# A change to a kernel

A Trainium2 kernel in Tile. Each change is traced through the code before it is run; then its result is given, and at the end why.

## The inputs

From the reference program:

~~~python
D_MODEL = 1024
BATCH = 1
SEQ = 256
DEPTH = 1
HEAD_DIM = 64
RET_W = 3 * D_MODEL // 8
RET_HEADS = RET_W // HEAD_DIM
HGRN_W = 3 * D_MODEL // 8
HGRN_HEADS = HGRN_W // HEAD_DIM
HGRN_DK = HEAD_DIM
GLA_W = D_MODEL // 4
GLA_HEADS = GLA_W // HEAD_DIM
GLA_DK = HEAD_DIM // 2
GLA_QK = GLA_HEADS * GLA_DK
GLA_GATE_RANK = 16
GLA_TAU = 16.0
D_MIX = RET_W + HGRN_W + GLA_W
CHUNK = 64
ROPE_BASE = 10000.0
EPS = 1e-6
F_MIN = 1e-30
N_GROUPS = 4
EXPERTS_PER_GROUP = 8
N_EXPERTS = N_GROUPS * EXPERTS_PER_GROUP
TOP_K_INNER = 2
D_EXPERT = D_MODEL // 4
N_MOD = 6
IN_PROJ_SIZES = (RET_W,) * 4 + (HGRN_W,) * 4 + (GLA_QK, GLA_QK, GLA_W, GLA_W, GLA_GATE_RANK)
IN_PROJ_DIM = sum(IN_PROJ_SIZES)
DEPTH_2 = 2
SSM_EXPAND = 2
SSM_D_INNER = SSM_EXPAND * D_MODEL
SSM_HEAD_DIM = 64
SSM_HEADS = SSM_D_INNER // SSM_HEAD_DIM
SSM_GROUPS = 4
SSM_STATE = 128
SSM_CONV = 4
SSM_CHUNK = 128
SSM_CONV_DIM = SSM_D_INNER + 2 * SSM_GROUPS * SSM_STATE
ATT_HEAD_DIM = 64
REL_BUCKETS = 32
def setup_inputs(seed=0):
    out = dict(first_inputs(seed))
    for name, value in second_inputs(seed + 1).items():
        if name != "x":
            out[name + "_2"] = value
    return out
def setup_inputs(seed=0):
    import zlib
    import numpy as np
    out = dict(_drawn_inputs(seed))
    spreads = {}
    factors = {'norm_mix': 4.782,
     'norm_ffn': 4.519,
     'ret_norm': 6.799,
     'hgrn_norm': 8.0,
     'gla_wa2': 3.099,
     'gla_ba': 6.058,
     'gla_norm': 8.0,
     'router_group_b': 8.0,
     'router_expert_b': 6.1,
     'norm_mix_g_2': 2.903,
     'norm_ffn_g_2': 3.069,
     'hy_conv_b_2': 8.0,
     'hy_d_skip_2': 32.8,
     'hy_ssm_norm_g_2': 4.72,
     'rel_table_2': 8.0,
     'cv_b_pw1_2': 8.0,
     'cv_b_dw_2': 8.0,
     'cv_ln_g_2': 5.306,
     'cv_ln_b_2': 31.939,
     'cv_b_pw2_2': 23.661}
    for name, (base, spread) in spreads.items():
        noise = np.random.default_rng([zlib.crc32(name.encode()), seed]).standard_normal(out[name].shape)
        drawn = base * np.exp(spread * noise) if base else spread * noise
        out[name] = jnp.asarray(drawn.astype(out[name].dtype))
    for name, factor in factors.items():
        out[name] = (out[name] * factor).astype(out[name].dtype)
    return out
~~~

## The kernel

This version passes the check below. Parts that the changes do not touch are left out, as marked.

~~~python
import math
from collections import deque
from contextlib import ExitStack
from itertools import chain, product, zip_longest
import numpy as np
import concourse.bass as bass
import concourse.tile as tile
from concourse import mybir
FT = mybir.dt.float32
FR = mybir.dt.float32r
I32 = mybir.dt.int32
AF = mybir.ActivationFunctionType
OP = mybir.AluOpType
# ... lines 14 to 99 left out
class Weights:
# ... lines 101 to 116 left out
    def add(self, key, srcs, shape, units=(), pool="a"):
# ... lines 118 to 160 left out
    def pump_units(self, upto=None, engine=None):
        while self.unext < len(self.units):
# ... lines 163 to 175 left out
            self.nc.scalar.activation(hv, src, AF.Copy)
# ... lines 177 to 220 left out
def _trace(ctx, tc, A, out, dbg, stop):
    nc = tc.nc
    V, S, G, P = nc.vector, nc.scalar, nc.gpsimd, nc.tensor
# ... lines 224 to 255 left out
    def spread(lbs, per=1):
        todo = deque(lbs)
        def then(name, b, n=per):
            for _ in range(min(n, len(todo))):
                k = todo.popleft()
# ... lines 261 to 328 left out
    wk = l1.enter_context(tc.tile_pool(name="wk1", bufs=1))
    def tmp(name, w=T, bufs=2):
        return wk.tile([128, w], FT, name=name, tag=name, bufs=bufs)
# ... lines 332 to 351 left out
    G.memset(epsc[:, 0:1], EPS)
    G.memset(epsc[:, 1:2], 1.0)
    ones_1 = epsc[:, 1:2]
    G.memset(epsc[:, 2:3], math.pi / 2)
    eps_c, one_c, hpi_c = epsc[:, 0:1], epsc[:, 1:2], epsc[:, 2:3]
    ones_d = const.tile([128, 1], FT, name="ones_d")
    G.memset(ones_d, 1.0 / 1024.0)
    posb = wk.tile([128, T], I32, name="posb", tag="t2", bufs=1)
    pos = A["positions"]
    G.dma_start(posb, bass.AP(tensor=pos.tensor, offset=pos.offset, ap=[[0, 128], [1, T]]))
    o_ = COFF["invf"][0]
    invf = wk.tile([128, 1], FT, name="invf")
    G.dma_start(invf, A["consts"][:, o_:o_ + 1])
# ... lines 365 to 367 left out
    def load_params(i):
        r = tmp("t1")[:, :128] if i == 0 else prest[:, i - 1]
        o = 0
        for v in vecs[i]:
# ... lines 372 to 374 left out
            G.dma_start(r[o:o + n], bass.AP(tensor=src.tensor, offset=src.offset + k0 * 128, ap=[[128, n], [1, 128]]))
# ... lines 376 to 378 left out
    def load_router():
        G.dma_start(wr[:, :, 0:4], A["router_group_w"][0].rearrange("(k p) n -> p k n", p=128))
        G.dma_start(wr[:, :, 4:36], A["router_expert_w"][0].rearrange("(k p) n -> p k n", p=128))
        for o, n, nm in ((0, 4, "router_group_b"), (4, 32, "router_expert_b")):
            src = A[nm]
            G.dma_start(rb[:, o:o + n], bass.AP(tensor=src.tensor, offset=src.offset, ap=[[0, 128], [1, n]]))
    load_params(0)
    G.dma_start(wa2, A["gla_wa2"][0])
# ... lines 387 to 390 left out
        ps = mis()
# ... lines 392 to 394 left out
    ps = mis()
# ... lines 396 to 399 left out
    def ada(l, b, kt):
# ... lines 401 to 405 left out
        ps = ada_ps[0][:, :w]
# ... lines 407 to 410 left out
        for k in range(h):
            for g in range(4):
                P.matmul(ps[32 * g:32 * g + 32, :], cs[:, col + k:col + k + 1].to_broadcast([128, 32]),
# ... lines 414 to 418 left out
        S.activation(sb[:, :w], ps, AF.Copy)
# ... lines 420 to 422 left out
    def ada_end(l, n, w, sb):
        bias = vcol["b_ada"] if l == 0 else vcol["ada_b_2"][:, 48 * l - 48:48 * l]
        for _ in range(5):
# ... lines 426 to 430 left out
        V.tensor_tensor(o, tp[:, :128 * w].rearrange("p (j g r) -> p g j r", g=4, r=32)[:, :, :, 0],
                        bias[:, n:n + 4 * w].rearrange("p (g j) -> p g j", g=4), op=OP.add)
# ... lines 433 to 442 left out
    def run(g):
        for _ in g:
            pass
    def later(n, f):
        def g():
            for _ in range(n):
# ... lines 449 to 451 left out
    class Squares:
# ... lines 453 to 455 left out
        def add(self, t, scale=1.0):
            self.todo.append((t, scale))
            while self.todo and (len(self.todo) > 1 or self.n == 7):
                if 1 < self.n < 7:
                    V.tensor_tensor(self.sum, self.sum, self.end[-1], op=OP.add)
                t, scale = self.todo.popleft()
                sq = const.tile([128, T], FT, name="sq", tag="sq", bufs=2) if self.n else self.sum
                S.activation(sq, t, AF.Square, scale=scale)
# ... lines 464 to 469 left out
    def rsqrt(ms, scale=1.0, w=2, v=None):
        y, t = (const.tile([128, 12], FT, name="nw", tag="nw", bufs=9)[:, :w] for _ in range(2))
        if v is None:
            v = const.tile([128, 12], FT, name="nw", tag="nw", bufs=9)[:, :w]
            V.tensor_scalar(v, ms, scale, EPS, op0=OP.mult, op1=OP.add)
        V.tensor_scalar(y.bitcast(I32), v.bitcast(I32), -0.5, 1597463007.0, op0=OP.mult, op1=OP.add)
        for _ in range(3):
# ... lines 477 to 480 left out
    def along(r, ps):
        for c in range(2):
            P.matmul(ps[:, c * 128:(c + 1) * 128], r[:, c:c + 1].to_broadcast([128, 128]), ident, start=True, stop=True)
        return ps[:, :T]
    def rstd_of(sq, fill=None):
        ps = mis()
# ... lines 487 to 493 left out
    def modulate(pool, gain, shift, scale):
        a = pool.tile([128, 8], FT, name="modA", tag="modA", bufs=2)
        V.scalar_tensor_tensor(a, scale, 1.0, gain, op0=OP.add, op1=OP.mult)
        return a, shift
    def norm_split(pool, rstd, a, b, hi, lo, lead=None):
        xns = []
        for kt in range(9):
            if kt < 8:
                xn = pool.tile([128, T], FT, name="xn", tag="t0", bufs=2)
                V.scalar_tensor_tensor(xn, xT[:, kt], a[:, kt:kt + 1], rstd, op0=OP.mult, op1=OP.mult)
                S.activation(hi[:, kt], xn, AF.Identity, bias=b[:, kt:kt + 1])
                xns.append(xn)
            if lead and kt == 1:
                ws.pump_lead(lead, 3, G)
# ... lines 508 to 512 left out
        P.matmul(ps, wh, xh, start=start, stop=False)
        P.matmul(ps, wh, xl, start=False, stop=False)
        P.matmul(ps, wl, xh, start=False, stop=stop)
# ... lines 516 to 523 left out
    def dense_B(name, blocks, K, xh, xl, evac, lead=False, n0=0, order=None, late=0):
# ... lines 525 to 531 left out
        if lead:
            ks = order or list(range(nk))
            pss = [acc() for _ in range(3)]
            us = [ws.unit((name, b, 0, j)) for b, j, _, _ in tiles[:3]]
            for k, i in [*product(ks[:late], range(2)), *product(ks[:late], [2]), *product(ks[late:], range(3))]:
                (b, j, w, _), ps, (wh, wl) = tiles[i], pss[i], us[i]
# ... lines 538 to 546 left out
        while n < len(tiles):
# ... lines 548 to 550 left out
            pss = [acc() for _ in range(nn_)]
# ... lines 552 to 592 left out
    pst = [mis() for _ in range(4)]
# ... lines 594 to 604 left out
    ps = mis()
# ... lines 606 to 612 left out
    S.activation(lbt[:, 1], lbt[:, 0], AF.Exp)
# ... lines 614 to 631 left out
    V.tensor_scalar(ang, ang, invf, None, op0=OP.mult)
    MAGIC = 12582912.0
    V.tensor_scalar(nn, ang, 1.0 / (2 * math.pi), MAGIC, op0=OP.mult, op1=OP.add)
    V.tensor_scalar(nn, nn, MAGIC, None, op0=OP.subtract)
# ... lines 636 to 643 left out
    S.activation(cosT, nn, AF.Sin, bias=hpi_c, scale=-1.0)
# ... lines 645 to 667 left out
    G.tensor_copy(wlev, w01)
# ... lines 669 to 674 left out
    E = wk.tile([128, 1024], FT, name="E", tag="X", bufs=2)
# ... lines 676 to 682 left out
    def pause(n):
        for _ in range(n):
            yield True
    def forget_gates():
# ... lines 687 to 689 left out
        V.scalar_tensor_tensor(E[:, 768:], yg, -1.0, yg, op0=OP.mult, op1=OP.min)
        S.activation(E, E, AF.Exp)
        yield True
        S.activation(L, E, AF.Ln, bias=one_c)
        yield True
        s = wk.tile([128, 768], FT, name="s", tag="mt1")
        S.activation(s, L[:, :768], AF.Exp, scale=-1.0)
# ... lines 697 to 705 left out
        for u in range(3):
            r = slice(u * 256, u * 256 + 256)
            V.scalar_tensor_tensor(gk[:, u], E[:, r], omlb[:, u:u + 1], s[:, r], op0=OP.mult, op1=OP.mult)
        for _ in range(6):
            yield True
        for h in (1, 0):
# ... lines 712 to 716 left out
            S.activation(lfh[:, 2 * h:2 * h + 2], pv, AF.Copy)
# ... lines 718 to 721 left out
    def ev_fg(n, ps, w):
        if n < 3:
            V.tensor_scalar(E[:, n * 256:n * 256 + 256], ps[:, :T], -1.0, 80.0, op0=OP.mult, op1=OP.min)
            return
        S.activation(gaT, ps[:16, :T], AF.Copy)
# ... lines 727 to 735 left out
    def ev_rot(n, ps):
        q = tmp("rq")
        S.activation(q, ps[:, :T], AF.Copy)
        V.tensor_tensor(rqk[:, n], ps[:, :T], cosT, op=OP.mult)
        pipes.append(rotate(n, q))
    def ev_gq(n, ps, w):
        if n < 2:
            S.activation((gq if n == 0 else gk)[:, 3], ps[:, :T], AF.Copy)
        elif n < 5:
            t_ = tmp("t0")
            S.activation(t_, ps[:, :T], AF.Tanh, scale=0.5)
# ... lines 747 to 751 left out
    def ev_vt(b, c, ps):
        for o, w, sc, s0 in VOFF[b]:
            S.activation(vtok[:, c, o:o + w], ps[:, s0:s0 + w], AF.Copy, scale=sc)
# ... lines 755 to 758 left out
        return wk.tile([128, 2, 384], FT, name="mt", tag=f"mt{i}")
    def pv(mt, voff, ot):
# ... lines 761 to 773 left out
        S.activation(oT[:, ot], po[:, :T], AF.Copy)
    dmask = cc("dm").rearrange("p (l t) -> p l t", l=6)
    bdm = cc("bd").rearrange("p (b t) -> p b t", b=4)
    def recur(u, heads, voff0, ot0, i):
        X = wk.tile([128, 2, 8, 128], FT, name="X", tag="X", bufs=2)
        for c in range(2):
            for hf_ in range(2):
# ... lines 781 to 784 left out
                S.activation(X[:, c, hf_ * 4:hf_ * 4 + 4, :], ps.rearrange("p (l t) -> p l t", l=4), AF.Exp)
# ... lines 786 to 796 left out
        for _ in range(3):
            yield True
        for pr in range(len(heads) // 2):
            mt = mt_pool(i)
            for a in range(2):
# ... lines 802 to 825 left out
                V.tensor_tensor(dt_, Dv[:, :, 0:6, :], dmask[:, None].to_broadcast([128, 2, 6, 32]), op=OP.mult)
# ... lines 827 to 829 left out
                V.tensor_tensor(mta[:, 0::2].rearrange("p c (b t) -> p c b t", b=4),
                                ds_[:, :, None].to_broadcast([128, 2, 4, 32]),
                                bdm[:, None].to_broadcast([128, 2, 4, 32]), op=OP.mult)
                for b in (0, 2):
                    s_ = slice(32 * b, 32 * b + 32)
                    S.activation(mta[s_, 0::2, 32 * b + 32:32 * b + 64], Dv[s_, :, 6, :], AF.Copy)
                S.activation(mta[0:64, 0::2, 64:128], L[0:64, 128:256].rearrange("p (c t) -> p c t", c=2), AF.Copy)
                S.activation(mta[:, 1], L[:, 0:128], AF.Copy)
# ... lines 838 to 842 left out
    def head_norms(i0, n):
# ... lines 844 to 849 left out
        ps = mis()
# ... lines 851 to 855 left out
        for _ in range(3):
            yield True
        for k in range(n):
            ps = mis()
            for c in range(2):
                for a in range(2):
                    q_ = (k * 2 + c) * 2 + a
                    P.matmul(ps[64 * a:64 * a + 64, c * 128:(c + 1) * 128], r[:, q_:q_ + 1].to_broadcast([128, 64]), ident,
# ... lines 864 to 910 left out
    def ev_gate(n, ps, w):
        i = gate_of[n]
        t_ = tmp("t0")
        S.activation(t_, ps[:, :T], AF.Tanh, scale=0.5)
# ... lines 915 to 933 left out
    def halves():
        for i in gate_of + [None]:
            if i is not None:
                yield from until(("m", i))
                S.activation(ohi[:, i], oT[:, i], AF.Copy)
# ... lines 939 to 948 left out
    with ExitStack() as l1:
        wk = l1.enter_context(tc.tile_pool(name="wkm", bufs=1, reuse_waits="tile"))
# ... lines 951 to 959 left out
        G.memset(ones_f, 1.0)
# ... lines 961 to 964 left out
        def shift_rows():
            yield True
            ps = pada.tile([128, 512], FT, name="adaps", tag="adaps", bufs=1)
            for kt in range(8):
                P.matmul(ps[:, :36], b1[:, kt:kt + 1].to_broadcast([128, 128]), wr[:, kt], start=(kt == 0), stop=(kt == 7))
# ... lines 970 to 976 left out
        def route(kt):
# ... lines 978 to 983 left out
            if kt == 3:
                for c in range(2):
                    S.activation(ht[:, c], tp[c], AF.Copy)
            elif kt == 7:
                S.activation(ht[:, 2], tp[1], AF.Copy)
# ... lines 989 to 1006 left out
        ps = acc()
# ... lines 1008 to 1015 left out
        def token_major(g, c):
# ... lines 1017 to 1019 left out
            S.activation(oh, src, AF.Copy, scale=rm[:, c:c + 1])
# ... lines 1021 to 1026 left out
        def first_max(dst, src, n, mx, m2):
# ... lines 1028 to 1030 left out
            V.tensor_tensor(dst, src, mx[:, :, :, None].to_broadcast(sh), op=OP.is_equal)
            yield True
            V.tensor_tensor(dst, dst, r8[:, None, None, 8 - n:8].to_broadcast(sh), op=OP.mult)
# ... lines 1034 to 1036 left out
            V.tensor_tensor(dst, dst, m2[:, :, :, None].to_broadcast(sh), op=OP.is_equal)
# ... lines 1038 to 1044 left out
        for _ in zip(first_max(o1, lge, 8, v1, m1), first_max(g1h, lgg, 4, gm, mg)):
# ... lines 1046 to 1051 left out
        V.tensor_tensor(ei, o1, o2, op=OP.add)
        V.tensor_tensor(se, ei, gb[:, :, :, None].to_broadcast([128, 2, 4, 8]), op=OP.mult)
        ps = acc()
# ... lines 1055 to 1068 left out
        V.tensor_tensor(slot, pv, sel, op=OP.mult)
        V.tensor_scalar(slot, slot, most[:, 1:2], 1.0, op0=OP.mult, op1=OP.subtract)
        w32 = sm("w32", 32)
        def weights():
            ge, gs, gw = sm("ge", 1, 4), sm("gs", 1), sm("gw", 4)
            t1, t2 = sm("t1w", 4), sm("t2w", 4)
            V.tensor_tensor(ge, lgg, gm[:, :, :, None].to_broadcast([128, 2, 1, 4]), op=OP.subtract)
            V.tensor_tensor(t2, v2, v1, op=OP.subtract)
            S.activation(ge, ge, AF.Exp)
            S.activation(t2, t2, AF.Exp)
# ... lines 1079 to 1082 left out
            V.tensor_tensor(gw, gb, gs.to_broadcast([128, 2, 4]), op=OP.mult)
# ... lines 1084 to 1086 left out
            V.tensor_tensor(o1, o1, t1[:, :, :, None].to_broadcast(sh), op=OP.mult)
            V.tensor_tensor(o2, o2, t2[:, :, :, None].to_broadcast(sh), op=OP.mult)
            V.tensor_tensor(w32.rearrange("p c (g e) -> p c g e", g=4), o1, o2, op=OP.add)
        def dense_experts():
# ... lines 1091 to 1094 left out
            for kt in range(8):
                V.scalar_tensor_tensor(xn, xT[:, kt], a1[:, kt:kt + 1], rst, op0=OP.mult, op1=OP.mult)
                S.activation(hF[kt // 4][:, kt % 4], xn, AF.Identity, bias=b1[:, kt:kt + 1])
            for e in range(32):
                ps = mis()
                for c in range(2):
                    P.matmul(ps[:, c * 128:(c + 1) * 128], w32[:, c, e:e + 1].to_broadcast([128, 128]), ident,
                             start=True, stop=True)
                V.tensor_copy(cw_, ps[:, :T])
                hid = [const.tile([128, T], FT, name="sqsum", tag="sqsum", bufs=2) for _ in range(2)]
# ... lines 1105 to 1128 left out
        def prep(r):
# ... lines 1130 to 1132 left out
            for c in range(2):
                V.tensor_tensor(D[:, c].rearrange("p (e s) -> p e s", e=8),
                                iota[:, None].to_broadcast([128, 8, 32]),
                                slot[:, c, 8 * r:8 * r + 8][:, :, None].to_broadcast([128, 8, 32]), op=OP.is_equal)
# ... lines 1137 to 1139 left out
            X = wk.tile([128, 8, 256], FT, name="X", tag="X", bufs=2)
            for h in range(4):
# ... lines 1142 to 1148 left out
                for a in range(2):
# ... lines 1150 to 1152 left out
                    else:
                        S.activation(X[:, kt], o, AF.Identity, bias=bexp[:, kt:kt + 1])
# ... lines 1155 to 1195 left out
        def turned(hid):
# ... lines 1197 to 1200 left out
            S.activation(hT, ps[:, :256], AF.Copy)
            return hT
        def down(r, p_, hT, wsl):
# ... lines 1204 to 1206 left out
            for h in range(2):
                py = acc()
                for j in range(2):
                    for i in range(4):
                        o = j * 128 + 32 * i
                        P.matmul(py[32 * i:32 * i + 32, :], hT[:, o:o + 32],
                                 half(raws[i], j)[:, h * 512:h * 512 + 512], start=(j == 0), stop=(j == 1))
                s_ = slice(h * 512, h * 512 + 512)
                S.activation(Y[0][:, s_], py, AF.Copy, scale=wsl)
                V.scalar_tensor_tensor(Y[1][:, s_], py, wsl, Y[0][:, s_].bitcast(FT), op0=OP.mult, op1=OP.subtract)
# ... lines 1217 to 1221 left out
        G.memset(gf2, 1.0 / 1024.0)
        V.scalar_tensor_tensor(gf2[:, 0:2, 1], gfin[:, 6:8], 1.0 / 1024.0, gfin[:, 6:8], op0=OP.mult, op1=OP.mult)
        G.memset(gf2[:, 2, 1:2], 0.0)
        G.memset(gf2[:, 3, 0:1], 0.0)
        def combine(Ys, C, last=False, fours=(0, 1)):
            if last:
                q = [wk.tile([128, 8, T], FT, name="X", tag="X", bufs=2) for _ in range(2)]
                sums = [acc() for _ in range(2)]
            for f in range(8):
# ... lines 1231 to 1236 left out
                if last:
                    S.activation(q[0][:, f], xT[:, f], AF.Square)
                    if f < 6:
                        S.activation(q[1][:, f], xT[:, f], AF.Square, scale=gfin[:, f:f + 1])
                    if 1 < f < 7:
                        V.tensor_tensor(q[0][:, 0], q[0][:, 0], q[0][:, f - 1], op=OP.add)
                        G.tensor_tensor(q[1][:, 0], q[1][:, 0], q[1][:, f - 1], op=OP.add)
# ... lines 1244 to 1248 left out
        ready, before = deque(), None
        nxt = prep(0)
        for _ in range(3):
            next(nxt)
        weights()
        for r in range(4):
            X, C = ready.popleft()
# ... lines 1256 to 1292 left out
    def ffn(l, mod, gain, sq, fill, fin=None):
        with ExitStack() as lx:
# ... lines 1295 to 1305 left out
            def ev(i, ps, w):
# ... lines 1307 to 1314 left out
                S.activation(ghi[:, n], g, AF.Copy)
# ... lines 1316 to 1318 left out
            turned_ = [mis() for _ in range(4)] if fin is not None else []
# ... lines 1320 to 1324 left out
                V.scalar_tensor_tensor(xT[:, n], ps[:, :T], mod[:, 40 + n:41 + n], xT[:, n], op0=OP.mult, op1=OP.add)
                sq.add(xT[:, n])
                if fin is not None:
                    xg = wk.tile([128, T], FT, name="xg", tag="t0", bufs=2)
                    V.tensor_scalar(xg, xT[:, n], fin[:, n:n + 1], None, op0=OP.mult)
                    later(2, lambda: turn_out(n, xg))
            dense_B(f"dn{l}", cols256(0, 1024), 2816, lambda k: ghi[:, k], lambda k: glo[:, k], ev2)
            drain()
        return (sq, turned_) if fin is not None else sq
    with ExitStack() as l2:
        hl = l2.enter_context(tc.tile_pool(name="hl2", bufs=1, reuse_waits="tile"))
        dr = l2.enter_context(tc.tile_pool(name="dr2", bufs=1, space=bass.MemoryType.DRAM))
        wk = l2.enter_context(tc.tile_pool(name="wk2", bufs=1, reuse_waits="tile"))
        hhi = hl.tile([128, 8, T], FR, name="hhi")
        hlo = hl.tile([128, 8, T], FR, name="hlo")
        mod = mods[1]
        def tmp(name, w=T, bufs=2, dt=FT):
            return wk.tile([128, w], dt, name=name, tag=name, bufs=bufs)
        def yslab(tag, dt=FT):
            return wk.tile([128, 8, T], dt, name=tag, tag=tag, bufs=2)
        a1, b1 = modulate(wk, vcol["norm_mix_g_2"][:, 0:8], mod[:, 0:8], mod[:, 8:16])
        V.tensor_tensor(a1, a1, gfin, op=OP.mult)
        norm_split(wk, rst, a1, b1, hhi, hlo)
        rfin = wk.tile([128, T], FT, name="rfin", tag="ry")
        S.activation(rfin, along(r1, mis()), AF.Copy)
        def end_norm():
            for k in range(8):
                yield True
                V.scalar_tensor_tensor(xT[:, k], xT[:, k], gfin[:, k:k + 1], rfin, op0=OP.mult, op1=OP.mult)
        pipes.append(end_norm())
        xh = lambda k: hhi[:, k]
        xl = lambda k: hlo[:, k]
        if dbg and stop == "h1":
            dbg("hhi", hhi)
            dbg("hlo", hlo)
        if stop == "h1":
            return
        hrow = wk.tile([128, 2, 32], FT, name="hrw")
        for i, nm in enumerate(("hy_dt_bias_2", "hy_a_log_2")):
            src = A[nm]
            G.dma_start(hrow[:, i], bass.AP(tensor=src.tensor, offset=src.offset, ap=[[0, 128], [1, 32]]))
        S.activation(hrow[:, 1], hrow[:, 1], AF.Exp)
        dsk = wk.tile([128, 16], FT, name="dsk")
        src = A["hy_d_skip_2"]
        for a in range(2):
            G.dma_start(dsk[64 * a:64 * a + 64], bass.AP(tensor=src.tensor, offset=src.offset + a,
                                                         ap=[[0, 64], [2, 16]]))
        dts = wk.tile([128, 2, 32], FT, name="dts")
        dA = wk.tile([128, 2, 32], FT, name="dA")
        def ev_dt(n, ps, w):
            pdt = wk.tile([32, T], FT, name="pdt", tag="t1", bufs=2)
            S.activation(pdt, ps[:32, :T], AF.Copy)
            pipes.append(softplus(pdt))
        def softplus(pdt):
            for _ in range(3):
                yield True
            x_, na, e, u, l, d_ = (wk.tile([128, 2, 32], FT, name=f"d{i}") for i in range(6))
            ps = mis()
            for c in range(2):
                P.transpose(ps[:, c * 32:c * 32 + 32], pdt[:, c * 128:(c + 1) * 128], ident[:32, :32])
            V.tensor_tensor(x_, ps[:, :64].rearrange("p (c h) -> p c h", c=2), hrow[:, 0:1].to_broadcast([128, 2, 32]),
                            op=OP.add)
            V.scalar_tensor_tensor(na, x_, -1.0, x_, op0=OP.mult, op1=OP.min)
            S.activation(e, na, AF.Exp)
            yield True
            V.tensor_scalar(u, e, 1.0, None, op0=OP.add)
            yield True
            S.activation(l, u, AF.Ln)
            V.scalar_tensor_tensor(d_, u, -1.0, e, op0=OP.add, op1=OP.subtract)
            V.reciprocal(u, u)
            V.scalar_tensor_tensor(d_, d_, -1.0, u, op0=OP.mult, op1=OP.mult)
            yield True
            yield True
            V.tensor_tensor(l, l, d_, op=OP.add)
            V.scalar_tensor_tensor(dts, x_, 0.0, l, op0=OP.max, op1=OP.add)
            V.scalar_tensor_tensor(dA, dts, -1.0, hrow[:, None, 1].to_broadcast([128, 2, 32]), op0=OP.mult, op1=OP.mult)
            for _ in range(10):
                yield True
            ps = mis()
            P.matmul(ps[:, :32], cc("SLk"), dA[:, 0], start=True, stop=True)
# ... lines 1405 to 1411 stand in the diff
            rows.extend(load_rows(j) for j in range(2))
        cum = wk.tile([128, 3, 32], FT, name="cum")
# ... lines 1414 to 1421 stand in the diff
        y = [wk.tile([128, 4, T], FT, name="y", tag="y4", bufs=5) for _ in range(4)]
        ylo = []
        yhi = [yslab("yh8", FR) for _ in range(2)]
        bcT = wk.tile([128, 8, T], FT, name="bcT")
        cw = vcol[("hy_conv_w_2")]
        cbm = wk.tile([128, 4, 3, 128], FT, name="cbm")
        Ub = cc("Uk")
        def groups_cb():
            for g in range(4):
                ps = mis()
                P.matmul(ps[:, 0:256], bcT[:, g, 0:128], bcT[:, 4 + g, 0:256], start=True, stop=True)
                P.matmul(ps[:, 256:384], bcT[:, g, 128:256], bcT[:, 4 + g, 128:256], start=True, stop=True)
                pv_ = ps[:, :384].rearrange("p (b t) -> p b t", b=3)
                V.tensor_tensor(cbm[:, g, 0::2], pv_[:, 0::2], Ub[:, None].to_broadcast([128, 2, 128]), op=OP.mult)
                S.activation(cbm[:, g, 1], pv_[:, 1], AF.Copy)
                yield True
        rel = wk.tile([32, 48], FT, name="rel")
        nc.sync.dma_start(rel, A["rel_table_2"])
        NREL = 765
        rbd = dr.tile([16, NREL], FT, name="rbd")
        def rel_bias():
            o = COFF["oh"][0]
            for g, (o_, n) in enumerate(((0, 255), (255, 256), (511, 127), (638, 127))):
                oht, mkt, rbv = tmp("t1"), tmp("zs", bufs=4), tmp("yt")
                G.dma_start(oht[:32, :n], A["consts"][:32, o + o_:o + o_ + n])
                G.dma_start(mkt[:16, :n], A["consts"][:16, o + NREL + o_:o + NREL + o_ + n])
                for _ in range(5):
                    yield True
                ps = mis()
                gi = max(0, g - 1)
                P.matmul(ps[:16, :n], rel[:, 16 * gi:16 * gi + 16], oht[:32, :n], start=True, stop=True)
                V.tensor_tensor(rbv[:16, :n], ps[:16, :n], mkt[:16, :n], op=OP.add)
                nc.sync.dma_start(rbd[:, o_:o_ + n], rbv[:16, :n])
        def ev_xbc(n, ps, w):
            ch = 16 + n if n < 8 else n - 8
            a_ = tmp("q0", bufs=4)
            S.activation(a_, ps[:, :T], AF.Identity, bias=vcol["hy_conv_b_2"][:, ch:ch + 1],
                         scale=cw[:, 72 + ch:73 + ch])
            for s_ in (1, 2, 3):
                i = (3 - s_) * 24 + ch
                V.scalar_tensor_tensor(a_[:, s_:], ps[:, :T - s_], cw[:, i:i + 1], a_[:, s_:], op0=OP.mult, op1=OP.add)
            later(2, lambda: S.activation(bcT[:, n] if n < 8 else y[n // 4 - 2][:, n % 4], a_, AF.Silu))
            if n == 7:
                later(5, lambda: pipes.extend([groups_cb(), rel_bias()]))
        dense_B("xbc", XB[:4], 1024, xh, xl, ev_xbc, lead=True)
        dense_B("dt", [[(5120, 32)]], 1024, xh, xl, ev_dt)
        dense_B("xbd", XB[4:], 1024, xh, xl, ev_xbc, n0=8)
        drain()
        if dbg and stop == "cb":
            dbg("cbm", cbm)
            dbg("dts", dts)
            dbg("dA", dA)
            dbg("bcT", bcT)
        if stop == "cb":
            return
        sqs = wk.tile([128, T], FT, name="sqs")
        sgn = vcol["hy_ssm_norm_g_2"]
        zss = {}
        def ssd(j):
            g, yj = j // 4, y[j // 4][:, j % 4]
# ... lines 1482 to 1516 stand in the diff
            yield True
            yz = tmp("yz")
            V.tensor_tensor(yz, yt, zss.pop(j), op=OP.mult)
            sq = sqs if j == 0 else tmp("sq")
            G.tensor_tensor(sq, yz, yz, op=OP.mult)
            if j:
                G.tensor_tensor(sqs, sqs, sq, op=OP.add)
            if j % 4 == 0:
                ylo.append(wk.tile([128, 4, T], FR, name="ylo", tag="y4", bufs=5))
            hi, lo = yhi[j // 8][:, j % 8], ylo[j // 4][:, j % 4]
            S.activation(hi, yz, AF.Copy, scale=sgn[:, j:j + 1])
            V.scalar_tensor_tensor(lo, yz, sgn[:, j:j + 1], hi.bitcast(FT), op0=OP.mult, op1=OP.subtract)
        def ev_z(n, ps, w):
            s = tmp("t1")
            S.activation(s, ps[:, :T], AF.Tanh, scale=0.5)
            zs = tmp("zs", bufs=4)
            V.scalar_tensor_tensor(zs, s, 1.0, ps[:, :T], op0=OP.add, op1=OP.mult)
            zss[n] = zs
            pipes.append(ssd(n))
        dense_B("z", cols256(0, 2048), 1024, xh, xl, ev_z)
        def load_bias(j):
            bt = wk.tile([128, 2, 514], FT, name="bt", tag="y4", bufs=5)
            for a in range(2):
                base = rbd.offset + (2 * j + a) * NREL
                nc.gpsimd.dma_start(bt[:, a, 128:386], bass.AP(
                    tensor=rbd.tensor, offset=base, ap=[[1, 2], [4, 64], [1, 258]]))
                for o in (0, 386):
                    for g in range(2):
                        nc.gpsimd.dma_start(bt[:, a, o + 64 * g:o + 64 * g + 64], bass.AP(
                            tensor=rbd.tensor, offset=base + 511 + 127 * g, ap=[[0, 2], [1, 64], [1, 64]]))
            return bt
        def att(j, qs, k_, v, bt):
            yield True
            p2 = mis()
            for c in range(2):
                P.transpose(p2[:, c * 128:(c + 1) * 128], v[:, c * 128:(c + 1) * 128], ident)
            vt = wk.tile([128, 2, 128], FT, name="vtk", tag="xd", bufs=2)
            S.activation(vt, p2[:, :T].rearrange("p (c f) -> p c f", c=2), AF.Copy)
            KO, DO = (128, 0), (0, 256)
            def scores(cc_):
                ko, do = KO[cc_], DO[cc_]
                rs, pss = (slice(0, 64), slice(64, 128)), [mis() for _ in range(2)]
                for r, ps in zip(rs, pss):
                    P.matmul(ps[:, ko:ko + 256], qs[0][r, cc_ * 128:(cc_ + 1) * 128], k_[r, :], start=True, stop=True)
                for g in range(2):
                    for ci in range(2):
                        o = (2 * cc_ + ci) * 64
                        for r, ps in zip(rs, pss):
                            P.matmul(ps[64 * ci:64 * ci + 64, do + 64 * g:do + 64 * g + 64], qs[1 + g][r, o:o + 64],
                                     k_[r, 3 - 2 * cc_ - ci:256:4], start=True, stop=True)
                out_ = []
                for a, ps in enumerate(pss):
                    s = wk.tile([128, 384], FT, name="s", tag="M", bufs=MB)
                    st = wk.tile([128, 4], FT, name="st", tag="st", bufs=4)
                    V.tensor_tensor_reduce(out=s, in0=ps[:, :384], in1=bt[:, a, 130 * cc_:130 * cc_ + 384], scale=1.0,
                                           scalar=-3.0e38, op0=OP.add, op1=OP.max, accum_out=st[:, 0:1])
                    V.tensor_scalar(st[:, 1:2], st[:, 0:1], -1.0, None, op0=OP.mult)
                    S.activation(s, s, AF.Exp, bias=st[:, 1:2], accum_out=st[:, 2:3])
                    out_.append((s, st))
                return out_
            def merge(cc_, s, st):
                ko, do = KO[cc_], DO[cc_]
                d = s[:, do:do + 64]
                V.reciprocal(st[:, 3:4], st[:, 2:3])
                V.tensor_tensor(d, d, s[:, do + 64:do + 128], op=OP.add)
                for ci in range(2):
                    c = 3 - 2 * cc_ - ci
                    rr = slice(64 * ci, 64 * ci + 64)
                    V.tensor_tensor(s[rr, ko + c:ko + 256:4], s[rr, ko + c:ko + 256:4], d[rr], op=OP.add)
                V.tensor_scalar(s[:, ko:ko + 256], s[:, ko:ko + 256], st[:, 3:4], None, op0=OP.mult)
            def turn(cc_, s, pT):
                ps = mis()
# ... lines 1589 to 1595 stand in the diff
            yield True
            merge(0, *sa[0])
            yield True
# ... lines 1599 to 1605 stand in the diff
            turn(0, sa[1][0], pT[1])
            yield True
            merge(1, *sb[1])
            yield True
            turn(1, sb[0][0], pT[0])
            yield True
            turn(1, sb[1][0], pT[1])
            yield True
            yield True
            po = mis()
            for sc in range(2):
                for a, p_ in enumerate(pT):
                    P.matmul(po[64 * a:64 * a + 64, :T], vt[:, sc, 64 * a:64 * a + 64], p_[:, sc], start=(sc == 0),
                             stop=(sc == 1))
            pv_ = po[:, :T].rearrange("p (c j) -> p c j", c=4)[:, ::-1, ::-1]
            oh_ = ahi[:, j].rearrange("p (j c) -> p c j", c=4)
            ol_ = alo[:, j].rearrange("p (j c) -> p c j", c=4)
            S.activation(oh_, pv_, AF.Copy)
            V.tensor_tensor(ol_, pv_, oh_.bitcast(FT), op=OP.subtract)
        hold = []
        def ev_qkv(n, ps, w):
            j, kind = divmod(n, 5)
            if kind < 3:
                q = tmp(f"q{kind}", bufs=2 if kind else 4)
                S.activation(q.rearrange("p (c j) -> p c j", c=4),
                             ps[:, :T].rearrange("p (j c) -> p c j", c=4)[:, ::-1, ::-1], AF.Copy, scale=0.125)
                hold.append(q)
            elif kind == 3:
                k_ = tmp("kk")
                S.activation(k_, ps[:, :T], AF.Copy)
                hold.append(k_)
            else:
                v = tmp("vv")
                S.activation(v, ps[:, :T], AF.Copy)
                pipes.append(att(j, hold[0:3], hold[3], v, bts.pop(j)))
                del hold[:]
                if j < 4:
                    bts[j + 4] = load_bias(j + 4)
        dense_B("qkv0", QB[:2], 1024, xh, xl, ev_qkv)
        drain()
        ry = tmp("ry", bufs=1)
        psum_banks(3, reuse_waits="tile")
        def y_norm():
            yield True
            ps = mis()
            for c in range(2):
                P.matmul(ps[:, c:c + 1], sqs[:, c * 128:(c + 1) * 128], ones_d, start=True, stop=True)
            r = rsqrt(ps[:, 0:2], scale=0.125)
            yield True
            yield True
            S.activation(ry, along(r, mis()), AF.Copy)
        pipes.append(y_norm())
        if dbg and stop == "ssd":
            for i in range(4):
                dbg(f"y{i}", ylo[i])
            dbg("yh0", yhi[0])
            dbg("yh1", yhi[1])
            dbg("ry", ry)
        if stop == "ssd":
            return
        bts = {0: load_bias(0)}
        def ev_houty(n, ps, w):
            t_ = tmp("t0")
            V.scalar_tensor_tensor(t_, ps[:, :T], 0.5, ry, op0=OP.mult, op1=OP.mult)
            V.scalar_tensor_tensor(xT[:, n], t_, mod[:, 16 + n:17 + n], xT[:, n], op0=OP.mult, op1=OP.add)
        dense_B("houty", cols256(0, 1024), 2048, lambda k: yhi[k // 8][:, k % 8],
                lambda k: ylo[k // 4][:, k % 4], ev_houty)
        ahi, alo = yslab("yh8", FR), yslab("yh8", FR)
        bts.update((j, load_bias(j)) for j in (1, 2, 3))
        dense_B("qkv", QB[2:], 1024, xh, xl, ev_qkv, n0=4)
        for k in ada_at["h1", 0]:
            tick()
            ada(*k)
            tick()
        drain()
        if dbg and stop == "att":
            dbg("ahi", ahi)
            dbg("alo", alo)
        if stop == "att":
            return
# ... lines 1686 to 1702 left out
    for n in range(8):
        for i in range(NPE[n]):
            G.tensor_scalar(diag[n][:, i], ident, tap(i, n), None, op0=OP.mult)
# ... lines 1706 to 1711 left out
    with ExitStack() as l3:
        hl = l3.enter_context(tc.tile_pool(name="hl3", bufs=1, reuse_waits="tile"))
        wk = l3.enter_context(tc.tile_pool(name="wk3", bufs=1, reuse_waits="tile"))
# ... lines 1715 to 1727 left out
        for t_ in ups:
            G.memset(t_[:, :30], 0.0)
        b1c = vcol["cv_b_pw1_2"]
        b1h = wk.tile([128, 16], FT, name="b1h")
        V.tensor_scalar(b1h, b1c, 0.5, None, op0=OP.mult)
        hold = {}
        sq = Squares()
        def conv(n):
# ... lines 1736 to 1739 left out
            S.activation(pd, up[:, 30:], AF.Identity, bias=vcol["cv_b_dw_2"][:, n:n + 1], scale=tap(30, n))
            c2 = wk.tile([128, 2, T], FT, name="c2", tag="c2", bufs=2)
            for i in range(4):
                for j in range(NG[n] // 2 * i // 4, NG[n] // 2 * (i + 1) // 4):
                    pr_ = wk.tile([128, 2, T], FT, name="pr_", tag="pr_", bufs=3) if j else c2
                    for h in range(2):
                        t = p0 + 2 * j + h
                        S.activation(pr_[:, h], up[:, t:t + T], AF.Copy, scale=tap(t, n))
                    if j:
                        G.tensor_tensor(c2, c2, pr_, op=OP.add)
# ... lines 1750 to 1753 left out
            G.tensor_tensor(c2[:, 0], c2[:, 0], c2[:, 1], op=OP.add)
# ... lines 1755 to 1757 left out
            if n >= 4:
                for c in range(2):
                    P.matmul(ps[:, c * 128:(c + 1) * 128], mcol[:, c:c + 1].to_broadcast([128, 128]), ident,
# ... lines 1761 to 1766 left out
            if 4 < n < 7:
                G.tensor_tensor(usum, u[:, 4] if n == 5 else usum, c1, op=OP.add)
            if n == 3:
                for _ in range(3):
# ... lines 1771 to 1777 left out
        def centre():
            yield True
            S.activation(mu, along(mcol, mis()), AF.Copy)
            for n in range(4):
                yield True
                (G if n % 2 else V).tensor_tensor(u[:, n], u[:, n], mu, op=OP.add)
                yield True
                sq.add(u[:, n])
        def ev_pw1(i, ps, w):
            n, gt = divmod(i, 2)
            if not gt:
                a_ = tmp("a_")
                S.activation(a_, ps[:, :T], AF.Identity, bias=b1h[:, n:n + 1], scale=0.5)
# ... lines 1791 to 1793 left out
            S.activation(sg_, ps[:, :T], AF.Tanh, bias=b1h[:, 8 + n:9 + n], scale=0.5)
# ... lines 1795 to 1798 left out
        ps = mis()
# ... lines 1800 to 1813 left out
        ps = mis()
        S.activation(rm, along(dl[:, 4:6], ps), AF.Copy)
        uhi, ulo = hhi, hlo
        t1s = []
        for n in range(9):
            if n < 8:
# ... lines 1820 to 1822 left out
                S.activation(t1, t0, AF.Silu, bias=vcol["cv_ln_b_2"][:, n:n + 1], scale=vcol["cv_ln_g_2"][:, n:n + 1])
                S.activation(uhi[:, n], t1, AF.Copy)
# ... lines 1825 to 1827 left out
        def ev_pw2(n, ps, w):
            t0 = tmp("t2")
            S.activation(t0, ps[:, :T], AF.Identity, bias=vcol["cv_b_pw2_2"][:, n:n + 1])
# ... lines 1831 to 1843 left out
    with ExitStack() as lf_:
        wk = lf_.enter_context(tc.tile_pool(name="wko", bufs=1, reuse_waits="tile"))
        ps = acc()
        sq.mean(ps)
        r = rsqrt(ps[:, 0:2])
        for c in range(2):
            ot = wk.tile([128, 1024], FT, name="ot", tag="ot", bufs=2)
            S.activation(ot[:, :512], turned_[2 * c], AF.Copy, scale=r[:, c:c + 1])
# ... lines 1852 to 1866 left out
~~~

## The check

Each version is built for the chip and then run in the instruction-level simulator with its race detector on. The run must end, and the outputs must be finite and agree with the reference within bounds. A version can fail by a data race, a semaphore race, a deadlock, NaN or inf, wrong values, a read of memory that it has not written, or a refusal by the build. The simulator fills memory that was never written with NaN and refuses most reads of bytes that still belong to an earlier tile. Tile gives a tile its slot at its first write; tiles of one tag take their slots in the order in which the code first writes them, while other ready work may be reordered; a deadlock over slots is found when the kernel is built.

## Change 1, to the kernel above

~~~diff
--- before.py
+++ after.py
@@ -1405,7 +1405,8 @@
             for c in range(2):
                 P.matmul(ps[:, 32 + 32 * c:64 + 32 * c], Ub, dA[:, c], start=True, stop=True)
                 P.matmul(ps[:32, 128 + 128 * c:256 + 128 * c], dA[:, c], Ub, start=True, stop=True)
-            V.tensor_copy(cum, ps[:, :96].rearrange("p (c h) -> p c h", c=3))
+            V.tensor_copy(cum[:, 0], ps[:, :32])
+            V.tensor_scalar(cum[:, 1:3], ps[:, 32:96].rearrange("p (c h) -> p c h", c=2), -1.0, None, op0=OP.mult)
             pdt = wk.tile([32, T], FT, name="pdt", tag="t1", bufs=2)
             S.activation(pdt, ps[:32, 128:384], AF.Copy, scale=-1.0)
             nc.gpsimd.dma_start(cumd, pdt)
@@ -1414,8 +1415,7 @@
         cumd = dr.tile([32, T], FT, name="cumd")
         rows, MB = deque(), 4
         def load_rows(j):
-            tag, bufs = (("M", MB), ("Lm", 2))[j % 3 // 2]
-            R = wk.tile([128, 2, 2, 128], FT, name="R", tag=tag, bufs=bufs)
+            R = wk.tile([128, 2, 2, 128], FT, name="R", tag="M", bufs=MB)
             nc.gpsimd.dma_start(R.rearrange("p a c t -> p (a c t)"), bass.AP(
                 tensor=cumd.tensor, offset=cumd.offset + 2 * j * T, ap=[[0, 128], [1, 2 * T]]))
             return R
@@ -1482,35 +1482,29 @@
             M = rows.popleft()
             if j < 14:
                 rows.append(load_rows(j + 2))
-            M01 = wk.tile([128, 2, 128], FT, name="M01", tag="M01", bufs=2)
+            E = wk.tile([128, 2, 3, 128], FT, name="E", tag="Lm", bufs=2)
             for a in range(2):
                 h = 2 * j + a
-                S.activation(M01[:, a], M[:, a, 1], AF.Exp, bias=cum[:, 0, h:h + 1], scale=-1.0)
+                S.activation(E[:, a, 1], M[:, a, 1], AF.Exp, bias=cum[:, 0, h:h + 1], scale=-1.0)
                 for c in range(2):
-                    if a:
-                        S.activation(M[:, a, c], M[:, a, c], AF.Relu, bias=cum[:, 1 + c, h:h + 1])
-                    else:
-                        V.tensor_scalar(M[:, a, c], M[:, a, c], cum[:, 1 + c, h:h + 1], 0.0, op0=OP.add, op1=OP.max)
-            yield True
-            S.activation(M, M, AF.Exp, scale=-1.0)
-            yield True
+                    S.activation(E[:, a, 2 * c], M[:, a, c], AF.Exp, bias=cum[:, 1 + c, h:h + 1], scale=-1.0)
+                yield True
             pe = mis()
             for c in range(2):
                 P.transpose(pe[:, c * 128:(c + 1) * 128], yj[:, c * 128:(c + 1) * 128], ident)
             xd = wk.tile([128, 2, 128], FT, name="xd", tag="xd", bufs=2)
             V.tensor_tensor(xd.rearrange("p c (h f) -> p c h f", h=2), pe[:, :T].rearrange("p (c h f) -> p c h f", c=2, h=2),
                             dts[:, :, 2 * j:2 * j + 2][:, :, :, None].to_broadcast([128, 2, 2, 64]), op=OP.mult)
-            V.tensor_tensor(M, M, cbm[:, g, 0::2][:, None].to_broadcast([128, 2, 2, 128]), op=OP.mult)
-            V.tensor_tensor(M01, M01, cbm[:, g, 1][:, None].to_broadcast([128, 2, 128]), op=OP.mult)
+            V.scalar_tensor_tensor(E, E, 1.0, cbm[:, g][:, None].to_broadcast([128, 2, 3, 128]), op0=OP.min, op1=OP.mult)
             yield True
             yield True
             py = mis()
             for c in range(2):
                 for a in range(2):
-                    P.matmul(py[64 * a:64 * a + 64, c * 128:(c + 1) * 128], xd[:, c, 64 * a:64 * a + 64], M[:, a, c],
+                    P.matmul(py[64 * a:64 * a + 64, c * 128:(c + 1) * 128], xd[:, c, 64 * a:64 * a + 64], E[:, a, 2 * c],
                              start=True, stop=(c == 0))
             for a in range(2):
-                P.matmul(py[64 * a:64 * a + 64, 128:256], xd[:, 0, 64 * a:64 * a + 64], M01[:, a], start=False,
+                P.matmul(py[64 * a:64 * a + 64, 128:256], xd[:, 0, 64 * a:64 * a + 64], E[:, a, 1], start=False,
                          stop=True)
             yt = tmp("yt")
             V.scalar_tensor_tensor(yt, yj, dsk[:, j:j + 1], py[:, :T], op0=OP.mult, op1=OP.add)
@@ -1589,7 +1583,7 @@
                 for sc in range(2):
                     o = KO[cc_] + sc * 128
                     P.transpose(ps[:, sc * 128:(sc + 1) * 128], s[:, o:o + 128], ident)
-                S.activation(pT[:, :, cc_ * 128:(cc_ + 1) * 128], ps[:, :256].rearrange("p (c t) -> p c t", c=2), AF.Copy)
+                S.activation(pT[:, :2, cc_ * 128:(cc_ + 1) * 128], ps[:, :256].rearrange("p (c t) -> p c t", c=2), AF.Copy)
             yield True
             sa = scores(0)
             yield True
@@ -1599,7 +1593,7 @@
             sb = scores(1)
             merge(0, *sa[1])
             yield True
-            pT = [wk.tile([128, 2, 256], FT, name="pT", tag="Lm", bufs=2) for _ in range(2)]
+            pT = [wk.tile([128, 3, 256], FT, name="pT", tag="Lm", bufs=2) for _ in range(2)]
             turn(0, sa[0][0], pT[0])
             yield True
             merge(1, *sb[0])
~~~

### Trace

1. The diff, hunk by hunk.
- `softplus`: one copy of `ps[:, :96]` into `cum` becomes a copy into `cum[:, 0]` and a `tensor_scalar` by -1.0 into `cum[:, 1:3]`.
- `load_rows`: R always takes tag "M", bufs MB = 4; it took "Lm" for every third j.
- `ssd`: M01 (tag "M01", 2 slots) disappears; E `[128, 2, 3, 128]` under tag "Lm", 2 slots, holds three blocks per head. The clamp before the exponential and the whole-M exponential go; four Exp with bias `cum[:, 1 + c]` and one `scalar_tensor_tensor` (min, mult) replace them. Yields move into the a loop.
- Matmul operands: `M[:, a, c]` becomes `E[:, a, 2 * c]`, `M01[:, a]` becomes `E[:, a, 1]`.
- `turn` writes `pT[:, :2, ...]`; pT grows to `[128, 3, 256]`, tag "Lm".

2. Coverage of `cum`. The PSUM tile gets columns 0 to 31 from `cc("SLk")`, 32 to 63 for c = 0 and 64 to 95 for c = 1. The copy reads 0 to 31; `ps[:, 32:96]` rearranged with c = 2 gives h = 32, matching `cum[:, 1:3]` of shape [128, 2, 32]. All 96 columns are written under the same name before `ssd` reads them. Both new instructions are VectorE with one PSUM input and an fp32 SBUF output, legal. Printed readers of `cum` are only the Exp biases in `ssd`; both `cum[:, 1 + c]` readers move to the new sign.

3. Sign. `pdt` is copied with scale=-1.0, so a row of R holds -C_t, where C is the running sum of dA. The old result was exp(-max(-C_t + C_s, 0)) = exp(min(C_t - C_s, 0)). The new Exp computes exp(-1 * (-C_t) + (-C_s)) = exp(C_t - C_s), and min with 1.0 gives exp(min(C_t - C_s, 0)). The same value on both sides of the diagonal; closed by `op0=OP.min`.

4. The middle block. It keeps exp(C_t + `cum[:, 0]`), with `cum[:, 0]` not negated. The Exp of M01 used the same bias and scale. It now also gets min with 1. Is that harmless? dA is `dts * -1 * exp(a_log)`, never positive, and `cum[:, 0]` was already used with this sign. The constant SLk is in a left-out part; by its use as the remainder of chunk 0, the exponent is a sum of nonpositive terms. The clamp then changes nothing beyond rounding.

5. Block indices. `cbm[:, g]` has blocks 0, 1, 2: block 0 is source and target in chunk 0, block 1 the cross term, block 2 chunk 1. `groups_cb` masks 0 and 2 with Ub and copies 1. E stores c = 0 at 0, cross at 1, c = 1 at 2, so the elementwise product pairs correctly. First trip j = 0, a = 0: `E[:, 0, 1]`, then `E[:, 0, 0]`, `E[:, 0, 2]`; after a yield the same for a = 1. All six blocks of 128 columns, 768 elements, are written before the VectorE pass over E. The matmuls read 2 * c = 0 and 2, and 1. Closed.

6. Overflow. For s > t in a chunk, C_t - C_s is positive, up to the sum of 127 steps, and may pass 88, so Exp may give +inf. The result is min(inf, 1.0) = 1, then times the masked zero of cbm: 0. No inf * 0 forms, because min is op0 and mult is op1. So E after the pass is finite. Can inf sit in E between the two instructions? Yes, if dt times the decay is large enough; the ranges of `hy_a_log_2` and `hy_dt_bias_2` are in left-out parts. The check as stated asks for finite outputs; a stricter per-instruction finiteness test would catch this. This is the residual risk.

7. Operand legality of the `scalar_tensor_tensor`. E is contiguous, 2 * 3 * 128. The cbm operand has steps 0, 128, 1 with counts 2, 3, 128; the last two merge to one run of 384, so it is at most three free dimensions and reducible to two. The replaced `tensor_tensor` had an unmergeable three-dimension pattern (`0::2`). Both inputs are in SBUF and start at partition 0, so the two-quadrant hang condition in the Trainium skill's Vector engine page does not arise. Output in place over in0 is element by element with the same pattern, and a two-source op has no 2-port mode. The Trainium skill does not say how many dimensions this instruction takes; the merged form equals in rank the passing dA instruction, `hrow[:, None, 1].to_broadcast([128, 2, 32])`. A small doubt remains if the builder does not merge.

8. Slots of "M". R is 2 * 2 * 128 * 4 = 2048 bytes, s 1536 bytes; 4 slots, maximum unchanged. Rows 0 and 1 load from `softplus`; `ssd(0)` loads row 2, `ssd(1)` row 3, `ssd(2)` row 4, which needs row 0 released. Row 0's last reader is now an Exp of `ssd(0)`, traced two yields in, earlier than the old matmul. Middle trip: row 9, loaded by `ssd(7)`, needs row 5, whose Exps need only its DMA, `cum` and an E slot. Last trip: `if j < 14` stops at row 15. `popleft` order matches append order.

9. Slots of "Lm". E(2) needs E(0) released by `ssd(0)`'s matmuls. Those need xd, E(0) and a PSUM bank, none of which depends on E(2). M01 had the same count of 2, first write at the same point and last read at the same matmuls, and xd also has 2. Can the new coupling of row loads close a cycle? Row j + 4 waits for Exps of j, which wait for E(j - 2), whose readers lie in an older pipeline: dependencies point only backwards. No cycle.

10. Attention. pT is 3 * 256 * 4 = 3072 bytes, equal to E's size. `turn` fills `[:, :2]` for both column halves over cc_ = 0 and 1; the final matmul reads `p_[:, sc]` for sc = 0, 1. Plane 2 is never read. The out slice shape [128, 2, 128] matches the source. Each `att` takes two pT, as before. `drain()` follows "qkv0".

11. Space. Lm goes from 2 * 2048 to 2 * 3072, +2048 bytes; M01 frees 2 * 1024 = 2048 bytes. Net zero.

12. Ordering. The ScalarE writes of E, the VectorE pass and the TensorE reads are all through tile names, so Tile places the waits. `cumd` is written by the gpsimd DMA before `rows.extend` reads it, as the same tracked DRAM tile. py keeps its accumulation flags and column ranges: start at c = 0 and c = 1, then the cross term with start=False on 128:256.

13. Weighing. Values, indices, slots, space and lifetimes all close. The riskiest new access is the unclamped Exp into `E[:, a, 2 * c]`, closed for the outputs by `op0=OP.min, op1=OP.mult` against 1.0; a transient inf stays possible and would matter only if intermediates are tested. The rank of the `scalar_tensor_tensor` operand is the second doubt. The forecast is a pass, with NaN or inf on the way as the main alternative.

Verdict before the run: it passes the check (chance of passing: 66 in 100).

### Result

The version produced NaN or inf.

~~~text
NonfiniteError: dt.float32@R_8446_set:[[512, 128], [1, 128]]_acted has 4253 nonfinite elements, 25.958251953125%
~~~

## Trying a fix

Step 6 found it. The 128 by 128 block of R (row pitch 512) is the input of the unclamped Exp into `E[:, a, 2 * c]`; 4253 of 16384 results are nonfinite. The bound must come before Exp.

~~~diff
--- before.py
+++ after.py
@@ -1488,5 +1488,6 @@
                 S.activation(E[:, a, 1], M[:, a, 1], AF.Exp, bias=cum[:, 0, h:h + 1], scale=-1.0)
                 for c in range(2):
-                    S.activation(E[:, a, 2 * c], M[:, a, c], AF.Exp, bias=cum[:, 1 + c, h:h + 1], scale=-1.0)
+                    V.tensor_scalar(E[:, a, 2 * c], M[:, a, c], cum[:, 1 + c, h:h + 1], None, op0=OP.max)
+                    S.activation(E[:, a, 2 * c], E[:, a, 2 * c], AF.Exp, bias=cum[:, 1 + c, h:h + 1], scale=-1.0)
                 yield True
             pe = mis()
~~~

With M = -C_t and `cum[:, 1 + c]` = -C_s, the maximum makes the exponent min(C_t, C_s) - C_s, never above zero. Exp stays at or below one, and valid entries keep their values. M is only read, so the middle block is untouched. No tile or byte is added, and E's first write stays the cross-term Exp. The remaining risk is a later fault that the stop hid, such as rank or slots; a pass is the likelier outcome. Chance of passing: 88 in 100.

The patched version passed the check.

The pass confirms that bounding the exponent before Exp removes the inf and that E's rank and slots hold; it shows nothing of a chip, where the patched version was not run. The patch cures the fault. It gives up part of the change: each diagonal block again has a clamp before its Exp, and R's release waits on VectorE too. For the diagonal blocks the later `op0=OP.min` against 1.0 is now redundant.

## Why change 1 failed

The check's result decides the rule: a nonfinite result of an activation fails, even where the outputs would be finite, so `op0=OP.min` comes too late. Before the change a Relu or `op1=OP.max` ahead of Exp with scale=-1.0 kept every diagonal exponent from being positive.

On a chip harm is unlikely (not run): an inf or a large number becomes 1.0, then meets the masked zero of `cbm`.

The trace in hindsight. Step 6 went wrong. It found that "Exp may give +inf" and let it pass with "The check as stated asks for finite outputs". The failure list names "NaN or inf" apart from wrong values and does not limit it to the outputs. Step 13 repeated this by ranking it as mattering only "if intermediates are tested".

The printed code gave warning: the passing kernel spent a Relu or `op1=OP.max` per block, plus a yield, to clamp before its Exp. `forget_gates` and `softplus` also bound arguments before Exp.

Step 8 is wrong in a detail: row 0's last Exp is traced one yield into `ssd(0)`, not two, since the a = 1 block follows only the first `yield True` of the loop. The slots close all the same.

The second doubt, operand rank, is settled: the patched version keeps the same `scalar_tensor_tensor` over E and `cbm[:, g]`, and passed.

To carry over. When a clamp moves from before an exponential to after it, bound the exponent on the masked side as well: a checker that tests the activation's own result rejects an inf that a later min and mask would erase.
